# Query tiles split and moved two tiles ahead in the attention phase, with one weight split deferred and new store waits on the shared staging buffer

A Trainium2 kernel in raw Bass, reviewed for correctness before it was run.

## The reference

~~~python
import jax, jax.numpy as jnp
from jax import lax
import numpy as np
D_MODEL = 1024
BATCH = 1
SEQ = 1024
DEPTH = 1
N_HEADS = 8
HEAD_DIM = 64
ATTN_WIDTH = N_HEADS * HEAD_DIM
IDX_HEADS = 8
IDX_DIM = 64
INDEX_TOPK_MAX = 256
CONV_WIDTH = 512
CONV_GROUPS = 8
CONV_K = 3
N_BRANCHES = 2
D_FF = 2816
FFN_CONV_K = 3
Q_BLOCK = 64
EPS = 1e-6
kernel_name = "hybrid_gated_dsa_shortconv_convffn"
SPLIT_SIZES = (
    ATTN_WIDTH,
    ATTN_WIDTH,
    ATTN_WIDTH,
    IDX_HEADS * IDX_DIM,
    IDX_DIM,
    IDX_HEADS,
    CONV_WIDTH,
    CONV_WIDTH,
    CONV_WIDTH,
    N_BRANCHES * D_MODEL,
)
IN_COLS = sum(SPLIT_SIZES)
def rms_norm(x, g):
    xf = x.astype(jnp.float32)
    y = xf * lax.rsqrt(jnp.mean(xf * xf, axis=-1, keepdims=True) + EPS)
    return (y * g.astype(jnp.float32)).astype(x.dtype)
def causal_dwconv(u, w):
    ksz = w.shape[0]
    s = u.shape[1]
    up = jnp.pad(u, ((0, 0), (ksz - 1, 0), (0, 0)))
    y = up[:, 0:s] * w[0]
    for j in range(1, ksz):
        y = y + up[:, j:j + s] * w[j]
    return y
def sparse_attention(q, k, v, iq, ik, iw):
    b, s = q.shape[0], q.shape[1]
    topk = min(INDEX_TOPK_MAX, s // 4)
    nb = s // Q_BLOCK
    scale = HEAD_DIM ** -0.5
    iw = iw.astype(jnp.float32) * (IDX_HEADS ** -0.5) * (IDX_DIM ** -0.5)
    ikf = ik.astype(jnp.float32)
    key_pos = jnp.arange(s)
    def to_blocks(a):
        return a.reshape((b, nb, Q_BLOCK) + a.shape[2:]).swapaxes(0, 1)
    starts = jnp.arange(nb) * Q_BLOCK
    def block(args):
        qb, iqb, iwb, start = args
        qpos = start + jnp.arange(Q_BLOCK)
        causal = key_pos[None, :] <= qpos[:, None]
        dots = jnp.einsum('bqhd,bsd->bqhs', iqb.astype(jnp.float32), ikf)
        score = jnp.einsum('bqhs,bqh->bqs', jax.nn.relu(dots), iwb)
        score = jnp.where(causal[None], score, -jnp.inf)
        top_val, top_idx = lax.top_k(score, topk)
        valid = jnp.isfinite(top_val)
        k_sel = jax.vmap(lambda kb, ib: kb[ib])(k, top_idx)
        v_sel = jax.vmap(lambda vb, ib: vb[ib])(v, top_idx)
        logits = jnp.einsum('bqhd,bqkhd->bqhk', qb, k_sel).astype(jnp.float32) * scale
        logits = jnp.where(valid[:, :, None, :], logits, -jnp.inf)
        p = jax.nn.softmax(logits, axis=-1).astype(v.dtype)
        return jnp.einsum('bqhk,bqkhd->bqhd', p, v_sel)
    out = lax.map(block, (to_blocks(q), to_blocks(iq), to_blocks(iw), starts))
    return out.swapaxes(0, 1).reshape(b, s, N_HEADS * HEAD_DIM)
def setup_inputs(seed: int = 0) -> dict:
    key = jax.random.key(seed)
    ks = jax.random.split(key, 16)
    f32 = jnp.float32
    def nrm(k, shape, scale):
        return jax.random.normal(k, shape, f32) * scale
    return {
        "x": jax.random.normal(ks[0], (BATCH, SEQ, D_MODEL), f32),
        "norm_mix_g": 1.0 + nrm(ks[1], (DEPTH, D_MODEL), 0.02),
        "w_in": nrm(ks[2], (DEPTH, D_MODEL, IN_COLS), D_MODEL ** -0.5),
        "b_gate": nrm(ks[3], (DEPTH, N_BRANCHES * D_MODEL), 0.02),
        "w_attn_out": nrm(ks[4], (DEPTH, ATTN_WIDTH, D_MODEL), ATTN_WIDTH ** -0.5),
        "conv_w": nrm(ks[5], (DEPTH, CONV_K, CONV_WIDTH), CONV_K ** -0.5),
        "w_conv_out": nrm(ks[6], (DEPTH, CONV_WIDTH, D_MODEL), CONV_WIDTH ** -0.5),
        "w_o": nrm(ks[7], (DEPTH, D_MODEL, D_MODEL), D_MODEL ** -0.5),
        "norm_ffn_g": 1.0 + nrm(ks[8], (DEPTH, D_MODEL), 0.02),
        "w_up": nrm(ks[9], (DEPTH, D_MODEL, 2 * D_FF), D_MODEL ** -0.5),
        "ffn_conv_w": nrm(ks[10], (DEPTH, FFN_CONV_K, 2 * D_FF), FFN_CONV_K ** -0.5),
        "w_down": nrm(ks[11], (DEPTH, D_FF, D_MODEL), D_FF ** -0.5),
        "norm_final_g": 1.0 + nrm(ks[12], (D_MODEL,), 0.02),
    }
def reference(x, norm_mix_g, w_in, b_gate, w_attn_out, conv_w, w_conv_out, w_o,
              norm_ffn_g, w_up, ffn_conv_w, w_down, norm_final_g):
    b, s, _ = x.shape
    split_points = list(np.cumsum(SPLIT_SIZES)[:-1])
    h = x
    for l in range(DEPTH):
        xn = rms_norm(h, norm_mix_g[l])
        proj = jnp.einsum('bsd,dc->bsc', xn, w_in[l])
        q, k, v, iq, ik, iw, ch, cb, cc, gates = jnp.split(proj, split_points, axis=-1)
        q = q.reshape(b, s, N_HEADS, HEAD_DIM)
        k = k.reshape(b, s, N_HEADS, HEAD_DIM)
        v = v.reshape(b, s, N_HEADS, HEAD_DIM)
        iq = iq.reshape(b, s, IDX_HEADS, IDX_DIM)
        attn = sparse_attention(q, k, v, iq, ik, iw)
        branch_a = jnp.einsum('bsc,cd->bsd', attn, w_attn_out[l])
        conv = causal_dwconv(cc * ch, conv_w[l])
        branch_c = jnp.einsum('bsc,cd->bsd', cb * conv, w_conv_out[l])
        g = jax.nn.sigmoid(gates + b_gate[l])
        g_a, g_c = jnp.split(g, N_BRANCHES, axis=-1)
        merged = g_a * branch_a + g_c * branch_c
        h = h + jnp.einsum('bsd,de->bse', merged, w_o[l])
        xn2 = rms_norm(h, norm_ffn_g[l])
        up = jnp.einsum('bsd,df->bsf', xn2, w_up[l])
        up = causal_dwconv(up, ffn_conv_w[l])
        gt, val = jnp.split(up, 2, axis=-1)
        h = h + jnp.einsum('bsf,fd->bsd', jax.nn.silu(gt) * val, w_down[l])
    return rms_norm(h, norm_final_g)
_drawn_inputs = setup_inputs
def setup_inputs(seed=0):
    import zlib
    import numpy as np
    out = dict(_drawn_inputs(seed))
    spreads = {}
    factors = {'b_gate': 8.0, 'norm_ffn_g': 4.434, 'norm_final_g': 2.894}
    for name, (base, spread) in spreads.items():
        noise = np.random.default_rng([zlib.crc32(name.encode()), seed]).standard_normal(out[name].shape)
        drawn = base * np.exp(spread * noise) if base else spread * noise
        out[name] = __import__('jax').numpy.asarray(drawn.astype(out[name].dtype))
    for name, factor in factors.items():
        out[name] = (out[name] * factor).astype(out[name].dtype)
    return out
~~~

## The kernel before

This version passed the check below.

Parts that the change does not touch are left out, as marked.

~~~python
from contextlib import ExitStack, contextmanager
import numpy as np
import concourse.bass as bass
from concourse import mybir
P = 128
D = 1024
S = 1024
DT = D // P
ST = S // P
NH = 8
HD = 64
PT_ = NH * HD // P
CW = 512
CT = CW // P
FF = 2816
FT = FF // P
TOPK = 256
EPS = 1e-6
HALF = 512
Q0, K0, V0 = 0, 512, 1024
IQ0, IK0, IW0 = 1536, 2048, 2112
CH0, CB0, CC0, G0 = 2120, 2632, 3144, 3656
PAIRS = ST * PT_
C_IKW = 0
C_IQ = 1
C_CONV = 5
C_GROUP = 17
C_Q = 29
C_K = 33
C_V = 37
C_GA = 41
C_AO = 49
C_WO = 53
C_FF = 61
N_CHUNKS = 127
T_GMIX, T_GFFN, T_GFIN, T_BIAS = 0, 8, 16, 24
T_CONV = 40
T_FCONV = T_CONV + 3 * CT
N_CONST = T_FCONV + 3 * 2 * FT
TAKEN = -3e38
ACAUSAL = -1e38
UNCHOSEN = -2e38
MASKED = -1e30
# ... lines 44 to 51 left out
DOTS = [(t, h) for t in range(2, ST) for h in range(NH)]
DOTS_BEFORE = [[0, 1, 1, 1, 1, 1, 1, 2], *[[1] * DT] * 5]
MIXED = len(DOTS_BEFORE)
# ... lines 55 to 62 left out
def tickets():
# ... lines 64 to 74 left out
    for w in range(PAIRS + 1):
# ... lines 76 to 78 left out
        if w >= 1:
            order += [("o", w - 1)]
        if (w >= 1 and p == 0 and w < PAIRS) or w == PAIRS - 1:
            order += [("sums", t if w == PAIRS - 1 else t - 1)]
    order += [("ao", e) for e in range(DT)] + [("wo", e) for e in range(DT)]
# ... lines 84 to 89 left out
def places(numbers):
    where, held, turn = {}, [0] * 4, 0
    for name in numbers:
        if name[0] == "conv" and name[1] < MIXED:
            pair = name[1] % 2
            turn = 1 - pair
# ... lines 96 to 102 left out
def build(nc, xT, wts, consts, outT, bc_dram, ga_dram):
    f32, f32r = mybir.dt.float32, mybir.dt.float32r
    ALU, ACT = mybir.AluOpType, mybir.ActivationFunctionType
    ds = bass.ds
    U = tickets()
    PLACE = places(U)
    scale = float(HD) ** -0.5
    iw_scale = float(NH) ** -0.5 * float(HD) ** -0.5
    KB = 1024
    base = 16512
    X = base
    Q = X + 64 * KB
    M = Q + 80 * KB
    W = M + 18 * KB
    G = W + 28 * KB
    Z = G + 8 * KB
# ... lines 119 to 127 left out
    small = at("small", [64], f32, Z + 2048)
    iw_tok = at("iw_tok", [ST, NH], f32, Z + 2304)
    negmax = at("negmax", [4], f32, Z + 2560)
    sums = at("sums", [2, NH], f32, Z + 2592)
# ... lines 132 to 136 left out
    x_in = at("x_in", [DT, S], f32, Q)
    nrm_wide = [at("nrm_wide0", [ST, P], f32, M + 2 * KB), at("nrm_wide1", [ST, P], f32, Q + 60 * KB)]
    rrms = [at("rrms0", [S], f32, M + 6 * KB), at("rrms1", [S], f32, Q + 56 * KB)]
    iq_raw = at("iq_raw", [2, S], f32, M + 10 * KB)
# ... lines 141 to 152 left out
    k_lo = at("k_lo", [2, S], f32r, G)
    v_hi = at("v_hi", [ST, NH * HD], f32r, Q + 48 * KB)
    v_lo = at("v_lo", [ST, NH * HD], f32r, Q + 64 * KB)
    mask = at("mask", [ST * (ST + 1) // 2 * P], f32, M)
    qs_twice = at("qs_twice", [2, PT_, 2, P], f32r, X)
    qs_hi = at("qs_hi", [2, PT_, P], f32r, X + 8 * KB)
# ... lines 159 to 161 left out
    rc_tok = at("rc_tok", [2, PT_, P], f32, G + 4 * KB)
    pt_hi = at("pt_hi", [2, ST, 2, P], f32r, X + 32 * KB)
    pt_lo = at("pt_lo", [2, ST, 2, P], f32r, X + 48 * KB)
    at_hi = at("at_hi", [PT_, S], f32r, X + 32 * KB)
    at_lo = at("at_lo", [PT_, S], f32r, X + 48 * KB)
# ... lines 167 to 178 left out
    with ctx:
        pair = [ctx.enter_context(nc.psum_tensor(f"pair{i}", [P, S], f32)) for i in range(4)]
        def sem(name):
            return ctx.enter_context(nc.semaphore(name))
# ... lines 183 to 192 left out
        x_scaled, xn_hi_done = sem("x_scaled"), sem("xn_hi_done")
        xn_lo_done = {"dve": sem("xn_lo_done_dve"), "pool": sem("xn_lo_done_pool")}
        iq_moved = [[sem(f"iq{p}_{what}_moved") for what in ("odd_hi", "odd_lo", "even_lo")] for p in range(PT_)]
        idx_scaled, idx_lo_done = sem("idx_scaled"), sem("idx_lo_done")
# ... lines 197 to 203 left out
        bc_stored = [sem("bc_stored0"), sem("bc_stored1")]
        ga_stored = [sem("ga_stored0"), sem("ga_stored1")]
        k_staged, k_lo_done, v_staged, v_lo_done = sem("k_staged"), sem("k_lo_done"), sem("v_staged"), sem("v_lo_done")
        k_moved = [[sem(f"k{p}_{what}_moved") for what in ("odd_hi", "even_lo", "odd_lo")] for p in range(PT_)]
# ... lines 208 to 219 left out
        result_gained = sem("result_gained")
        result_scaled = {"dve": sem("result_scaled_dve"), "pool": sem("result_scaled_pool")}
        out_stored = [sem("out_stored0"), sem("out_stored1")]
        block = ctx.enter_context(nc.Block())
# ... lines 224 to 227 left out
        def xm_lo(k):
            return xm_lo_parts[k // 4][:, k % 4]
        xn_lo_of = {"dve": [1, 3, 6], "pool": [0, 2, 4, 5, 7]}
        result_of = {"dve": [0, 1, 3, 4, 6, 7], "pool": [2, 5]}
        def psum(name):
            return pair[PLACE[name][0]]
# ... lines 234 to 258 left out
        def _(sp):
# ... lines 260 to 277 left out
            def move_keys(p):
# ... lines 279 to 284 left out
                sp.dma_start(k_even[HD:P], low[0:HD]).then_inc(k_moved[p][1], 16)
            def move_tile_queries(t):
                sp.wait_ge(qs_hi_done, t + 1)
                if t >= 2:
                    wait_output(sp, s_names(PT_ * (t - 1) - 1)[-1])
                for n in range(4):
                    a, half = divmod(n, 2)
                    sp.dma_start(qs_twice[half * HD:half * HD + HD, t % 2, :, a].bitcast(f32),
                                 qs_hi[a * HD:a * HD + HD, t % 2].bitcast(f32)).then_inc(q_moved[t % 2][n], 16)
            for c in range(2, C_AO + 5):
                load_chunk(c)
                if 0 <= c - (C_K + 5) < PT_:
                    move_keys(c - (C_K + 5))
                if c in (6, 7, 8):
                    for p in {6: (0, 1), 7: (2,), 8: (3,)}[c]:
                        move_queries(p)
                j, at_end = divmod(c - (C_GROUP + 2 + 5), 3)
                if at_end == 0 and 0 <= j < 4:
                    for e in (2 * j, 2 * j + 1):
                        sp.wait_ge(bc_done, e + 1)
                        sp.dma_start(bc_dram[e], conv_c[:, 2 + e % 2]).then_inc(bc_stored[e % 2], 16)
                e = c - (C_GA + 5)
                if 0 <= e < DT:
                    wait_evacuated(sp, ("ga", e))
                    sp.dma_start(ga_dram[e], stage[:, e % 2]).then_inc(ga_stored[e % 2], 16)
                    if e == DT - 2:
                        move_tile_queries(0)
            for t in range(1, ST):
                move_tile_queries(t)
            wait_evacuated(sp, s_names(PAIRS - 1)[-1])
            for n in range(2):
                sp.wait_ge(bc_stored[n], 16 * DT // 2)
                sp.wait_ge(ga_stored[n], 16 * DT // 2)
            for e in range(DT):
                if e >= 2:
                    sp.wait_ge(merged, e - 1)
                sp.dma_start(gate_in[:, e % 2, 0], ga_dram[e]).then_inc(gate_loaded[e % 2], 16)
                sp.dma_start(gate_in[:, e % 2, 1], bc_dram[e]).then_inc(gate_loaded[e % 2], 16)
                if e == 1:
                    sp.wait_ge(at_scaled, ST - 1 + PT_)
                    for d in range(DT):
                        sp.dma_start(h[:, d], xT[d]).then_inc(x_loaded[d], 16)
            for c in range(C_AO + 5, C_FF + 6):
                load_chunk(c)
            with sp.Fori(0, 5) as i:
                for n in range(12):
                    load_chunk(C_FF + 6 + n, i)
            for d in range(DT):
                who = "dve" if d in result_of["dve"] else "pool"
                sp.wait_ge(result_scaled[who], result_of[who].index(d) + 1)
                sp.dma_start(outT[d], result[:, d]).then_inc(out_stored[d % 2], 16)
            for n in range(2):
                sp.wait_ge(out_stored[n], 16 * DT // 2)
        @block.tensor
        def _(pe):
# ... lines 340 to 346 left out
            def product(name, slot, blocks, x_h, x_l, each_k=None, between=None, used=None):
# ... lines 348 to 351 left out
                if between is None:
                    for cols in both:
                        for n, b in enumerate(blocks):
                            if each_k is not None and cols == both[0]:
                                each_k(n)
                            last = step(n, b, cols)
                else:
                    for n, b in enumerate(blocks):
# ... lines 360 to 362 left out
                        for cols in both:
                            last = step(n, b, cols)
                        if used is not None and n < len(blocks) - 1:
                            last.then_inc(used, 1)
                last.then_inc(out_ready, 1)
# ... lines 368 to 373 left out
            def norm_sum(n):
# ... lines 375 to 378 left out
                pe.wait_ge(acc_done, DT * (n + 1))
                for t in range(ST):
                    last = nc.tensor.matmul(psum(name)[:, t:t + 1], nrm_acc[:, t * P:(t + 1) * P], ones[:, 0:1],
                                            start=True, stop=True)
                last.then_inc(out_ready, 1)
            def norm_spread(n):
                name = f"n{n}_bc"
                take_pair(name)
                pe.wait_ge(wide_done, n + 1)
                for t in range(ST):
                    last = nc.tensor.transpose(psum(name)[:, t * P:(t + 1) * P], nrm_wide[min(n, 1)][:, t], ident[:])
                last.then_inc(out_ready, 1)
# ... lines 391 to 409 left out
            def xn_ready(k):
                who = "dve" if k in xn_lo_of["dve"] else "pool"
                pe.wait_ge(xn_lo_done[who], xn_lo_of[who].index(k) + 1)
            chunk(C_IQ + 1, [("iq", 1)], *from_xn(), between=lambda n: norm_spread(0) if n == 5 else None)
            chunk(C_IQ + 2, [("iq", 2)], *from_xn())
            take_pair("iw_tok")
            pe.wait_ge(idx_scaled, 1)
            for t in range(ST):
                last = nc.tensor.transpose(psum("iw_tok")[:, t * NH:(t + 1) * NH],
                                           stage[HD:HD + NH, 0, t * P:(t + 1) * P], ident[HD:HD + NH, HD:HD + NH])
# ... lines 420 to 451 left out
            def v_transposes(p):
                take_pair(("vt", p))
                wait_evacuated(pe, ("v", p))
                for t in range(ST):
                    last = nc.tensor.transpose(psum(("vt", p))[:, t * P:(t + 1) * P],
                                               stage[:, 0, t * P:(t + 1) * P], ident[:])
                last.then_inc(out_ready, 1)
            for p in range(PT_):
                chunk(C_V + p, [("v", p)], *from_xn())
                if p:
                    v_transposes(p - 1)
            chunk(C_GA, [("ga", 0)], *from_xn())
            v_transposes(PT_ - 1)
            for e in range(1, DT - 1):
                chunk(C_GA + e, [("ga", e)], *from_xn())
            chunk(C_GA + DT - 1, [("ga", DT - 1)], *from_xn(), between=lambda k: None, used=xn_used)
            def logits(w, a):
                t, p = divmod(w, PT_)
                r = slice(HD * a, HD * a + HD)
                name, c = logits_of(w, a)
                if p == 0 and a == 0:
                    pe.wait_ge(qs_lo_done, t + 1)
                    for s in q_moved[t % 2]:
# ... lines 475 to 520 left out
            for w in range(PAIRS + 1):
                if w < PAIRS and wide(w):
                    for a in range(2):
                        transpose_probs(w, a)
# ... lines 525 to 531 left out
                if w >= 1:
                    probs_times_v(w - 1)
                if w >= 1 and w % PT_ == 0 and w < PAIRS:
                    reciprocals(w // PT_ - 1)
                if w == PAIRS - 1:
                    reciprocals(ST - 1)
            for j in range(4):
                chunk(C_AO + j, [("ao", 2 * j), ("ao", 2 * j + 1)], lambda k: at_hi[:, k], lambda k: at_lo[:, k],
# ... lines 540 to 543 left out
            def up(g, m, c, more=None, laps=0):
                chunk(c + m, [("up", g, m)], lambda k: xm_hi[:, k], xm_lo,
                      each_k=(lambda k: pe.wait_ge(gained_lo, DT + k + 1)) if g == 0 and m == 0 else None,
                      lap=more, laps_psum=laps)
            def down(g, c, more=None, laps=0):
# ... lines 549 to 567 left out
        def _(act):
            A = nc.scalar
# ... lines 570 to 583 left out
            def spread(n):
                wait_output(act, f"n{n}_bc")
                A.copy(rrms[min(n, 1)][:], psum(f"n{n}_bc")[:]).then_inc(freed(f"n{n}_bc"), 1)
            def after(c):
                split(c + 2)
            split(0)
            act.wait_ge(const_in, 16)
            for d in range(DT):
# ... lines 592 to 594 left out
                if d == 0:
                    split(1)
            after(C_IKW)
            act.wait_ge(acc_done, DT)
            A.copy(stage[0:HD + NH, 0], psum("ikw")[0:HD + NH]).then_inc(freed("ikw"), 1)
            wait_output(act, ("iq", 0))
            A.copy(stage[:, 1], psum(("iq", 0))[:]).then_inc(freed(("iq", 0)), 1)
            after(C_IQ)
            sqrt(0)
            spread(0)
            after(C_IQ + 1)
            act.wait_ge(idx_scaled, 1)
            A.copy(ik_hi[0:HD], stage[0:HD, 0]).then_inc(ik_hi_done, 1)
# ... lines 608 to 613 left out
            for p in range(1, PT_):
# ... lines 615 to 622 left out
                if p == 2:
                    after(C_IQ + p)
                wait_evacuated(act, ("iq", p))
                A.copy(iq_both[:, 2 * p], iq_raw[:, p % 2]).then_inc(iq_hi_done, 1)
            def relu(t, hh):
# ... lines 628 to 631 left out
                A.activation(rel[:, hh % 2, 0:n], psum(name)[:, 0:n], ACT.Relu).then_inc(freed(name), 1)
            after(C_IQ + PT_ - 1)
            def conv_hi(p):
                act.wait_ge(conv_step, 5 * (p + 1))
                A.copy(cv_hi[:, p], conv_b[:, p]).then_inc(conv_hi_done, 1)
            for n in range(3 * CT):
# ... lines 638 to 641 left out
                A.copy((conv_h, conv_c, conv_b)[which][:, p], psum(("conv", n))[:]).then_inc(freed(("conv", n)), 1)
                after(C_CONV + n)
                if n in (8, 11):
                    conv_hi((n - 8) // 3)
            for j in range(4):
                for n in range(2):
# ... lines 648 to 653 left out
                    A.activation(conv_c[:, n], psum(("gc", e))[:], ACT.Sigmoid,
                                 bias=const[:, T_BIAS + DT + e:T_BIAS + DT + e + 1]).then_inc(freed(("gc", e)), 1)
                    after(C_GROUP + 3 * j + n)
                    if j == 0 and n == 0:
                        conv_hi(2)
                        conv_hi(3)
                for n in range(2):
# ... lines 661 to 664 left out
                    A.copy(conv_c[:, 2 + n], psum(("co", e))[:]).then_inc(freed(("co", e)), 1)
                after(C_GROUP + 3 * j + 2)
            for p in range(PT_):
                wait_output(act, ("q", p))
# ... lines 669 to 671 left out
                A.copy(q_raw[:, p], psum(("q", p))[:]).then_inc(freed(("q", p)), 1)
                after(C_Q + p)
            for p in range(PT_):
                wait_output(act, ("k", p))
# ... lines 676 to 679 left out
                A.copy(k_both[:, 2 * p], psum(("k", p))[:]).then_inc(freed(("k", p)), 1)
                after(C_K + p)
            def v_split(p):
                wait_output(act, ("vt", p))
# ... lines 684 to 688 left out
                        act.wait_ge(s, 16)
                A.copy(stage[:, 1], psum(("vt", p))[:]).then_inc(v_staged, 1)
                A.copy(v_hi[:, :, p * P:(p + 1) * P], src).then_inc(freed(("vt", p)), 1)
            for p in range(PT_):
                wait_output(act, ("v", p))
                if p == 0:
                    for s in k_moved[2]:
                        act.wait_ge(s, 16)
                else:
                    wait_output(act, ("vt", p - 1))
                A.copy(stage[:, 0], psum(("v", p))[:]).then_inc(freed(("v", p)), 1)
                after(C_V + p)
                if p:
                    v_split(p - 1)
            def q_split(t):
                if t >= 2:
                    for s in q_moved[t % 2]:
                        act.wait_ge(s, 16 * (t // 2))
                    act.wait_ge(qs_lo_done, t - 1)
                A.copy(qs_hi[:, t % 2], q_raw[:, :, t * P:(t + 1) * P]).then_inc(qs_hi_done, 1)
            for e in range(DT):
                if e == 1:
                    v_split(PT_ - 1)
                    act.wait_ge(v_lo_done, PT_)
                if e == DT - 1:
                    act.wait_ge(xn_used, 4)
                    q_split(0)
                wait_output(act, ("ga", e))
                if e == 0:
                    wait_output(act, ("vt", PT_ - 1))
                if e >= 2:
                    act.wait_ge(ga_stored[e % 2], 16 * (e // 2))
                A.activation(stage[:, e % 2], psum(("ga", e))[:], ACT.Sigmoid,
                             bias=const[:, T_BIAS + e:T_BIAS + e + 1]).then_inc(freed(("ga", e)), 1)
                after(C_GA + e)
            def exponentials(w, a):
                t, p = divmod(w, PT_)
                x = probs[:, w % 2, a, 0:(t + 1) * P]
                if wide(w) or a == 1:
                    wait_evacuated(act, logits_of(w, a)[0])
                else:
                    act.wait_ge(first_max_done, w + 1)
                if t >= 2 and p == 0 and a == 0:
                    act.wait_ge(recip_done, t - 1)
                k, c = 2 * (w % 2) + a, 2 * p + a
                A.activation(x, x, ACT.Exp, scale=-1.0, bias=negmax[:, k:k + 1],
                             accum_out=sums[:, t % 2, c:c + 1]).then_inc(exp_done, 1)
            def probs_hi(name):
                w, src, place = transposed(name)
                wait_output(act, name)
                if w >= 2:
                    wait_output(act, ("o", w - 2))
                A.copy(place(pt_hi), src).then_inc(pt_hi_done, 1)
            def outputs(w):
                t, p = divmod(w, PT_)
                name = ("o", w)
                wait_output(act, name)
                cols = slice(t * P, (t + 1) * P)
                A.copy(q_raw[0:HD, p, cols], psum(name)[0:HD, 0:P])
                A.copy(q_raw[HD:P, p, cols], psum(name)[HD:P, P:2 * P]).then_inc(freed(name), 1)
            def reciprocals(t):
                wait_output(act, ("sums", t))
                if t >= 2:
                    act.wait_ge(at_scaled, t - 1)
                A.copy(rc_tok[:, t % 2].rearrange("p a b -> p (a b)"),
                       psum(("sums", t))[:, 0:PT_ * P]).then_inc(freed(("sums", t)), 1)
            def attention_hi(p):
                act.wait_ge(at_scaled, ST + p)
                A.copy(at_hi[:, p], q_raw[:, p]).then_inc(at_hi_done, 1)
            exponentials(0, 0)
            exponentials(0, 1)
            for w in range(PAIRS + 2):
                if w >= 2:
                    outputs(w - 2)
                if w == PAIRS:
                    reciprocals(ST - 1)
                    attention_hi(0)
                    attention_hi(1)
                if PT_ <= w < PAIRS and w % PT_ == 1:
                    reciprocals(w // PT_ - 1)
                names = pt_names(w) if w < PAIRS else []
                for n in range(2):
                    if n < len(names):
                        probs_hi(names[n])
                    if w + 1 < PAIRS:
                        exponentials(w + 1, n)
                if w % PT_ == 0 and w // PT_ + 1 < ST:
                    q_split(w // PT_ + 1)
            attention_hi(2)
            attention_hi(3)
            for e in range(DT):
                act.wait_ge(merged, e + 1)
                A.copy(mg_hi[:, e], stage[:, e % 2]).then_inc(mg_hi_done, 1)
                if e % 2:
                    after(C_AO + e // 2)
            def h_ready(e):
                wait_evacuated(act, ("wo", e))
                if e == 0:
                    act.wait_ge(mg_lo_done, DT)
            for d in range(DT):
                after_c = C_WO + d
                wait_output(act, ("wo", d))
                split(after_c + 2)
                h_ready(d)
                gained(d, h, T_GFFN, xm_hi)
                square(1, d, h)
            def tap2(g, m, col, laps=0):
                if g == 0 and m == 0:
                    act.wait_ge(first_up_scaled, 1)
                else:
                    wait_evacuated(act, ("up", g, m), laps)
                A.activation(ff_t[:, m], up_out[:, m % 2], ACT.Copy, scale=const[:, col]).then_inc(tap2_done, 1)
            def ffn_group(g, c, first=False, i=None):
                j = 0 if i is None else i
                lap = i
                groups = g + 2 * j
                for m in range(4):
                    if not first and m in (1, 3):
                        act.wait_ge(u_lo_done, 2 * groups - 1 + m // 2)
                    if not first and m in (0, 2):
                        act.wait_ge(silu_done, 2 * groups - 1 + m // 2)
                    col = T_FCONV + 12 * g + 3 * m + 2
                    col = slice(col, col + 1) if i is None else ds(col + 24 * i, 1)
                    wait_output(act, ("up", g, m), 24 * j)
                    if first and m == 0:
                        A.copy(up_out[:, 0], psum(("up", 0, 0))[:]).then_inc(freed(("up", 0, 0)), 1)
                        split(c + 2)
# ... lines 816 to 818 left out
                        spread(1)
                    elif not (first and m == 1):
                        split(c + m + 2, lap)
                    tap2(g, m, col, 6 * j)
# ... lines 823 to 851 left out
        def _(pool):
            G_ = nc.gpsimd
            def lo(c, lap=None):
                pool.wait_ge(w_hi_done, c + 1 + (0 if lap is None else 12 * lap))
                G_.tensor_tensor(w_lo[:, c % 2], w_raw[:, c % 3], w_hi[:, c % 2].bitcast(f32),
                                 ALU.subtract).then_inc(w_lo_done, 1)
            G_.memset(ident[:], 0.0).then_inc(ident_zero, 1)
            G_.memset(ones[:], 1.0).then_inc(fixed_ready, 1)
            G_.memset(mask[:, 0:mask_at(2)], 0.0).then_inc(ident_zero, 1)
            pool.wait_ge(ident_zero, 2)
            G_.affine_select(out=ident[:], in_=ident[:], compare_op=ALU.not_equal, fill=1.0, base=0,
                             pattern=[[-1, P]], channel_multiplier=1).then_inc(fixed_ready, 1)
# ... lines 864 to 868 left out
            for c in range(C_CONV + 1):
                lo(c)
            for d in xn_lo_of["pool"]:
                pool.wait_ge(xn_hi_done, d + 1)
                G_.tensor_tensor(xn_lo[:, d], x_in[:, d], xn_hi[:, d].bitcast(f32),
                                 ALU.subtract).then_inc(xn_lo_done["pool"], 1)
            def causal(t):
                pool.wait_ge(score_step, NH * (t - 1))
                diag = mask[:, mask_at(t) + t * P:mask_at(t + 1)]
                G_.affine_select(out=diag, in_=diag, compare_op=ALU.is_ge, fill=ACAUSAL, base=0,
                                 pattern=[[-1, P]], channel_multiplier=1).then_inc(causal_done, 1)
            for c in range(C_CONV + 1, C_GROUP + 4):
                lo(c)
                if C_CONV + 2 <= c < C_CONV + ST:
                    causal(c - C_CONV)
                if c in (C_CONV + 10, C_CONV + 13, C_GROUP + 2):
                    for p in {C_CONV + 10: (0,), C_CONV + 13: (1,), C_GROUP + 2: (2, 3)}[c]:
                        pool.wait_ge(conv_hi_done, p + 1)
                        G_.tensor_tensor(cv_lo[:, p], conv_b[:, p], cv_hi[:, p].bitcast(f32),
                                         ALU.subtract).then_inc(conv_lo_done, 1)
            for j in range(4):
                lo(C_GROUP + 3 * j + 4)
                for n in range(2):
                    e = 2 * j + n
                    wait_evacuated(pool, ("gc", e))
                    wait_evacuated(pool, ("co", e))
                    G_.tensor_tensor(conv_c[:, 2 + n], conv_c[:, 2 + n], conv_c[:, n],
                                     ALU.mult).then_inc(bc_done, 1)
                if j < 3:
                    lo(C_GROUP + 3 * j + 5)
                    lo(C_GROUP + 3 * j + 6)
            for c in range(C_GROUP + 14, C_K + 2):
                lo(c)
            for p in range(PT_):
                lo(C_K + p + 2)
                pool.wait_ge(k_staged, p + 1)
                wait_evacuated(pool, ("k", p))
                G_.tensor_tensor(k_lo[:, p % 2], stage[:, p % 2], k_both[:, 2 * p].bitcast(f32),
                                 ALU.subtract).then_inc(k_lo_done, 1)
            def v_lo_part(p):
                pool.wait_ge(v_staged, p + 1)
                wait_evacuated(pool, ("vt", p))
                G_.tensor_tensor(v_lo[:, :, p * P:(p + 1) * P],
                                 stage[:, 1].rearrange("p (t c) -> p t c", c=P),
                                 v_hi[:, :, p * P:(p + 1) * P].bitcast(f32), ALU.subtract).then_inc(v_lo_done, 1)
            for p in range(PT_):
                lo(C_V + p + 2)
                if p:
                    v_lo_part(p - 1)
            lo(C_GA + 2)
            v_lo_part(PT_ - 1)
            for c in range(C_GA + 3, C_AO + 2):
                lo(c)
            def widen(t):
                pool.wait_ge(recip_done, t + 1)
                if t >= 2:
                    wait_output(pool, ("sums", t - 2))
                G_.tensor_copy(rc_wide[:, t % 2].rearrange("p a (b c) -> p (a b) c", c=HD),
                               recips[:, t % 2].unsqueeze(2).to_broadcast([P, NH, HD])).then_inc(rc_widened, 1)
            def scale_outputs(t, pairs=slice(0, PT_)):
                wait_evacuated(pool, ("sums", t))
                for p in range(pairs.start, pairs.stop):
                    wait_evacuated(pool, ("o", PT_ * t + p))
                x = q_raw[:, pairs, t * P:(t + 1) * P]
                G_.tensor_tensor(x, x, rc_tok[:, t % 2, pairs], ALU.mult).then_inc(at_scaled, 1)
            for t in range(ST):
                widen(t)
                if t:
                    scale_outputs(t - 1)
            for p in range(PT_):
                scale_outputs(ST - 1, slice(p, p + 1))
            for c in range(C_AO + 2, C_FF + 6):
                lo(c)
            def u_lo_part(g, a, n):
                pool.wait_ge(u_hi_done, n)
                G_.tensor_tensor(u_lo[:, (g + 1) % 2, a], ff_t[:, 2 * a + 1], u_hi[:, (g + 1) % 2, a].bitcast(f32),
                                 ALU.subtract).then_inc(u_lo_done, 1)
            u_lo_part(0, 0, 1)
            u_lo_part(0, 1, 2)
            with pool.Fori(0, 5) as i:
                for n in range(2):
                    g = 1 + n
                    for m in range(6):
# ... lines 952 to 954 left out
                        if m == 3:
                            u_lo_part(g, 1, 4 * i + 2 * g + 2)
            for n, d in enumerate(result_of["pool"]):
                pool.wait_ge(result_gained, d + 1)
                wait_evacuated(pool, "n2_bc")
                G_.tensor_tensor(result[:, d], result[:, d], rrms[1][:], ALU.mult).then_inc(result_scaled["pool"], 1)
        @block.vector
        def _(dve):
            V = nc.vector
# ... lines 964 to 978 left out
            def norm_rms(n):
# ... lines 980 to 982 left out
                if n:
                    dve.wait_ge(wide_done, n)
                V.tensor_scalar(v, psum(a)[:, 0:ST], 1.0 / D, EPS, ALU.mult, ALU.add).then_inc(freed(a), 1)
                wait_evacuated(dve, a)
                V.tensor_copy(t, v).then_inc(var_done, 1)
# ... lines 988 to 995 left out
                else:
                    wait_output(dve, f"n{n - 1}_bc")
                V.tensor_copy(nrm_wide[min(n, 1)][:], y.unsqueeze(2).to_broadcast([P, ST, P])).then_inc(wide_done, 1)
            def gained_low(n, d, src, g0, lo_part, hi):
                dve.wait_ge(gained_hi, DT * n + d + 1)
# ... lines 1001 to 1053 left out
            wait_output(dve, "iw_tok")
            V.tensor_scalar(iw_tok[:].rearrange("p t h -> p (t h)"), psum("iw_tok")[:, 0:ST * NH], iw_scale, None,
                            ALU.mult).then_inc(freed("iw_tok"), 1)
            scale_iq(3)
# ... lines 1058 to 1095 left out
            ROUNDS = TOPK // 8
# ... lines 1097 to 1108 left out
            choose(4)
            for t in range(5, ST):
                topk_rounds(t, ROUNDS)
                choose(t)
            dve.wait_ge(mask_done, ST - 2)
            def q_split(t):
                dve.wait_ge(qs_hi_done, t + 1)
                if t >= 2:
                    wait_output(dve, s_names(PT_ * (t - 1) - 1)[-1])
                V.tensor_tensor(qs_lo[:, t % 2], q_raw[:, :, t * P:(t + 1) * P], qs_hi[:, t % 2].bitcast(f32),
                                ALU.subtract).then_inc(qs_lo_done, 1)
            def masked_max(w, a):
                t = w // PT_
                n = (t + 1) * P
                name, cols = logits_of(w, a)
                wait_output(dve, name)
                if w >= 2:
                    wait_output(dve, pt_names(w - 2)[a if wide(w - 2) else 0])
                k = 2 * (w % 2) + a
                ins = V.tensor_tensor_reduce(out=probs[:, w % 2, a, 0:n], in0=psum(name)[:, cols],
                                             in1=mask[:, mask_at(t):mask_at(t + 1)], scale=-scale, scalar=3e38,
                                             op0=ALU.add, op1=ALU.min, accum_out=negmax[:, k:k + 1])
                if wide(w) or a == 1:
                    ins.then_inc(freed(name), 1)
                else:
                    ins.then_inc(first_max_done, 1)
            def probs_lo(name):
                w, src, place = transposed(name)
                dve.wait_ge(pt_hi_done, pt_number[name])
                V.tensor_tensor(place(pt_lo), src, place(pt_hi).bitcast(f32), ALU.subtract).then_inc(freed(name), 1)
            q_split(0)
            for w in range(2):
                for a in range(2):
                    masked_max(w, a)
            for w in range(PAIRS):
                t, p = divmod(w, PT_)
                if p == PT_ - 1:
                    dve.wait_ge(exp_done, NH * (t + 1))
                    if t >= 2:
                        dve.wait_ge(rc_widened, t - 1)
                    V.reciprocal(recips[:, t % 2], sums[:, t % 2]).then_inc(recip_done, 1)
                for a in range(2):
                    if a < len(pt_names(w)):
                        probs_lo(pt_names(w)[a])
                    if w + 2 < PAIRS:
                        masked_max(w + 2, a)
                if p == 0 and t + 1 < ST:
                    q_split(t + 1)
            for p in range(PT_):
                dve.wait_ge(at_hi_done, p + 1)
                V.tensor_tensor(at_lo[:, p], q_raw[:, p], at_hi[:, p].bitcast(f32), ALU.subtract).then_inc(at_lo_done, 1)
            def merge_lo(e):
                dve.wait_ge(mg_hi_done, e + 1)
                V.tensor_tensor(mg_lo[:, e], stage[:, e % 2], mg_hi[:, e].bitcast(f32),
                                ALU.subtract).then_inc(mg_lo_done, 1)
            for e in range(DT):
                wait_output(dve, ("ao", e))
                if e >= 2:
                    dve.wait_ge(mg_lo_done, e - 1)
                dve.wait_ge(gate_loaded[e % 2], 32 * (e // 2 + 1))
                V.tensor_tensor(stage[:, e % 2], psum(("ao", e))[:], gate_in[:, e % 2, 0],
                                ALU.mult).then_inc(freed(("ao", e)), 1)
                wait_evacuated(dve, ("ao", e))
                V.tensor_tensor(stage[:, e % 2], stage[:, e % 2], gate_in[:, e % 2, 1], ALU.add).then_inc(merged, 1)
                if e:
                    merge_lo(e - 1)
            merge_lo(DT - 1)
            def add_to_h(name, e, more=0):
                wait_output(dve, name, more)
                V.tensor_tensor(h[:, e], psum(name)[:], h[:, e], ALU.add).then_inc(freed(name), 1)
            for e in range(DT):
                dve.wait_ge(x_loaded[e], 32)
                add_to_h(("wo", e), e)
                if e:
                    gained_low(1, e - 1, h, T_GFFN, xm_lo(e - 1), xm_hi)
# ... lines 1184 to 1265 left out
def kernel(**inputs):
# ... lines 1267 to 1282 left out
    ins = [nc.dram_tensor(n, v.shape, f32, kind="ExternalInput").ap() for n, v in arrays.items()]
    out = nc.dram_tensor("outT_dram", (DT, P, S), f32, kind="ExternalOutput").ap()
    bc_dram = nc.dram_tensor("bc_dram", (DT, P, S), f32, kind="Internal").ap()
    ga_dram = nc.dram_tensor("ga_dram", (DT, P, S), f32, kind="Internal").ap()
# ... lines 1287 to 1291 left out
~~~

## The change

The change prepares the queries of attention tiles 1 to 7 earlier. Tiles 0 and 1 are split into high and low parts and copied into `qs_twice` before attention starts, and tile t+2 is prepared while the third pair of tile t is in progress. The weight split that follows the last gate chunk moves behind the first two exponentials, so that softmax work begins sooner. The last gate store now sits behind the early query copies on the sync queue, so the first writers of `rc_tok` and `rc_wide` wait explicitly for the gate stores.

~~~diff
--- before.py
+++ after.py
@@ -308,9 +308,10 @@
                     wait_evacuated(sp, ("ga", e))
                     sp.dma_start(ga_dram[e], stage[:, e % 2]).then_inc(ga_stored[e % 2], 16)
                     if e == DT - 2:
                         move_tile_queries(0)
-            for t in range(1, ST):
+                        move_tile_queries(1)
+            for t in range(2, ST):
                 move_tile_queries(t)
             wait_evacuated(sp, s_names(PAIRS - 1)[-1])
             for n in range(2):
                 sp.wait_ge(bc_stored[n], 16 * DT // 2)
@@ -712,16 +713,18 @@
                     act.wait_ge(v_lo_done, PT_)
                 if e == DT - 1:
                     act.wait_ge(xn_used, 4)
                     q_split(0)
+                    q_split(1)
                 wait_output(act, ("ga", e))
                 if e == 0:
                     wait_output(act, ("vt", PT_ - 1))
                 if e >= 2:
                     act.wait_ge(ga_stored[e % 2], 16 * (e // 2))
                 A.activation(stage[:, e % 2], psum(("ga", e))[:], ACT.Sigmoid,
                              bias=const[:, T_BIAS + e:T_BIAS + e + 1]).then_inc(freed(("ga", e)), 1)
-                after(C_GA + e)
+                if e < DT - 1:
+                    after(C_GA + e)
             def exponentials(w, a):
                 t, p = divmod(w, PT_)
                 x = probs[:, w % 2, a, 0:(t + 1) * P]
                 if wide(w) or a == 1:
@@ -747,8 +750,10 @@
                 A.copy(q_raw[0:HD, p, cols], psum(name)[0:HD, 0:P])
                 A.copy(q_raw[HD:P, p, cols], psum(name)[HD:P, P:2 * P]).then_inc(freed(name), 1)
             def reciprocals(t):
                 wait_output(act, ("sums", t))
+                if t == 0:
+                    act.wait_ge(ga_stored[1], 16 * DT // 2)
                 if t >= 2:
                     act.wait_ge(at_scaled, t - 1)
                 A.copy(rc_tok[:, t % 2].rearrange("p a b -> p (a b)"),
                        psum(("sums", t))[:, 0:PT_ * P]).then_inc(freed(("sums", t)), 1)
@@ -756,8 +761,9 @@
                 act.wait_ge(at_scaled, ST + p)
                 A.copy(at_hi[:, p], q_raw[:, p]).then_inc(at_hi_done, 1)
             exponentials(0, 0)
             exponentials(0, 1)
+            after(C_GA + DT - 1)
             for w in range(PAIRS + 2):
                 if w >= 2:
                     outputs(w - 2)
                 if w == PAIRS:
@@ -771,10 +777,10 @@
                     if n < len(names):
                         probs_hi(names[n])
                     if w + 1 < PAIRS:
                         exponentials(w + 1, n)
-                if w % PT_ == 0 and w // PT_ + 1 < ST:
-                    q_split(w // PT_ + 1)
+                if w % PT_ == 2 and w // PT_ + 2 < ST:
+                    q_split(w // PT_ + 2)
             attention_hi(2)
             attention_hi(3)
             for e in range(DT):
                 act.wait_ge(merged, e + 1)
@@ -920,8 +926,10 @@
             for c in range(C_GA + 3, C_AO + 2):
                 lo(c)
             def widen(t):
                 pool.wait_ge(recip_done, t + 1)
+                if t == 0:
+                    pool.wait_ge(ga_stored[0], 16 * DT // 2)
                 if t >= 2:
                     wait_output(pool, ("sums", t - 2))
                 G_.tensor_copy(rc_wide[:, t % 2].rearrange("p a (b c) -> p (a b) c", c=HD),
                                recips[:, t % 2].unsqueeze(2).to_broadcast([P, NH, HD])).then_inc(rc_widened, 1)
@@ -1136,8 +1144,9 @@
                 w, src, place = transposed(name)
                 dve.wait_ge(pt_hi_done, pt_number[name])
                 V.tensor_tensor(place(pt_lo), src, place(pt_hi).bitcast(f32), ALU.subtract).then_inc(freed(name), 1)
             q_split(0)
+            q_split(1)
             for w in range(2):
                 for a in range(2):
                     masked_max(w, a)
             for w in range(PAIRS):
@@ -1151,10 +1160,10 @@
                     if a < len(pt_names(w)):
                         probs_lo(pt_names(w)[a])
                     if w + 2 < PAIRS:
                         masked_max(w + 2, a)
-                if p == 0 and t + 1 < ST:
-                    q_split(t + 1)
+                if p == 2 and t + 2 < ST:
+                    q_split(t + 2)
             for p in range(PT_):
                 dve.wait_ge(at_hi_done, p + 1)
                 V.tensor_tensor(at_lo[:, p], q_raw[:, p], at_hi[:, p].bitcast(f32), ALU.subtract).then_inc(at_lo_done, 1)
             def merge_lo(e):
~~~

## The check

The check is the build for the chip, then a run in the instruction-level simulator with its race detector on. The run must end, and the outputs must be finite and agree with the reference within bounds. The ways it can end:

A. it passes
B. a data race: two accesses to the same memory (SBUF, PSUM or DRAM) that nothing orders, a PSUM bank conflict among them
C. a semaphore race: a wait that different increments can meet, or an increment or clear that is not ordered with a wait and can change what the wait sees
D. deadlock or hang: instructions wait on each other for ever, whether the build finds the cycle, the simulator stops, or the run times out
E. NaN or inf turns up in an output or on the way
F. wrong values: finite, but they differ from the reference by more than the check allows
G. a read of memory that was never written or still holds another tile's data, or an access out of bounds
H. the build refuses the kernel: no space, an operand or instruction that the hardware rules do not allow, or a check of the builder such as low-precision accumulation
I. the chip stops the program with an error

## The review, before the run

Elided declarations are inferred from the layout arithmetic. `stage` must occupy the 8 KB at G, as `k_lo` does. `rc_tok` at G+4 KB then covers `stage[:, 1]`, and `rc_wide` covers `stage[:, 0]`.

**Early writes over xn.** `qs_twice` takes X to X+8 KB, `qs_hi` takes the next 4 KB, and `qs_lo` presumably the 4 KB after that. These are blocks 0 to 3 of `xn_hi`, at 4 KB each. `act.wait_ge(xn_used, 4)` precedes both splits, and the last gate chunk runs block by block. All slot-1 writes therefore lie in released blocks. SP and DVE inherit the order through `qs_hi_done >= 2`. Safe.

**Reuse of query slots.**
- `q_split(t+2)` on ACT runs at w = 4t+2, after both `exponentials(4t+3, n)`, so every logit of tile t is finished.
- It also waits for `q_moved[t % 2]` at 16·((t+2)//2) and for `qs_lo_done >= t+1`. Both readers of the old `qs_hi` are covered.
- SP and DVE still wait on `s_names(PT_ * (t - 1) - 1)[-1]` before overwriting `qs_twice` and `qs_lo`. Safe.

**Counts.** Splits 0 and 1 come up front. Then w = 2, 6, …, 22 give tiles 2 to 7 on ACT, and `p == 2 and t + 2 < ST` gives the same six on DVE. SP moves 0 and 1, then `range(2, ST)`. That is eight on each engine, in the same order. Tiles 0 and 1 use different `q_moved` parities. The move of tile 2 needs `qs_hi_done >= 3`, which follows ACT's own wait on the old count, so no increment overtakes a wait.

**Deadlock through the weight pipeline.** This place deserves the least trust.
- Deferring `after(C_GA + DT - 1)` puts `split(50)` behind `exponentials(0, 1)`.
- Pool's `lo(50)` waits for that split. SP's `load_chunk(53)` refills `w_raw` slot 2, so it should wait for `lo(50)`.
- The store of gate 7 follows `load_chunk(53)` on SP, so it is delayed until after the first exponentials.
- Those exponentials need logits 0, which need `q_moved[0]` and `qs_lo_done`, and they stand behind gate 7's sigmoid on ACT. Both moves are issued at e = 6, before `load_chunk(53)`. ACT releases gate 7 after waiting only for `ga_stored[1] >= 48`, from stores 1, 3 and 5.
- The new waits come later: `reciprocals(0)` runs at w = 5, and `widen(0)` follows `lo(50)` on Pool. No cycle.

**Deadlock in the attention loop.** DVE at w = 2 runs `masked_max(4, a)` before `q_split(2)`. Logits 4 belong to tile 1, whose low part and moves are already done. ACT reaches `q_split(2)` once `exponentials(3, 1)` finishes, which needs `masked_max(3, 1)` from DVE's w = 1. Logits 8 need tile 2, prepared at w = 2. This is the same pattern as before, shifted by two pairs.

**Staging buffer.** The tile 1 moves now precede gate store 7, so `q_moved[1]` can no longer imply that store. The new waits replace it. `ga_stored[1]` receives stores 1, 3, 5, 7 = 64, and `ga_stored[0]` receives 0, 2, 4, 6 = 64. Both equal `16 * DT // 2`. Later `rc_tok` and `rc_wide` writes follow on the same engines. Stores sharing a semaphore are never in flight together, because sigmoid e waits for store e−2. The Trainium skill's DMA page says one queue does not order completions, so explicit waits are the right tool.

**Deferred split.** It still follows `wait_output(act, ("ga", e))` for e = 7, so chunk 48 has released `w_hi` and `w_lo` slot 0. Split 51 comes only in the merge loop, so `w_hi_done` stays in order.

**q_raw.** `outputs` overwrites tile t only after its logits, which need `qs_lo_done >= t+1`. Safe.

**PSUM and numerics.** Tickets, pair placement and arithmetic are unchanged. No new unwritten read appears.

The remaining risk is in elided lines, such as an extra wait in `load_chunk` or `split`, or an aliased buffer.

A 0.84, B 0.07, C 0.02, D 0.04, E 0.005, F 0.015, G 0.005, H 0.003, I 0.002.

Forecast: A

## The result

The version passed the check.

## An earlier try

An earlier version of this change failed with a data race:

~~~text
RaceCondition: Single-core race (core 0)
WRITE(rc_tok_92) without proper synchronization with prior op READ(stage_52) that updates ga_stored1 to 64, but this WRITE only waited on ga_stored1 >= 48. The prior op is SDMA packets on HWDGE queue of SP (qSPDynamicHW) engines 0,1,2,3,4,5,6,7,8,9,10,11,12,13,14,15 (#110 on engine 0).
Prior Instruction I-311 :  SP DMACopy wait:S[evacuated1]>=17 out=[dt.float32@ga_dram_set+917504:[[1024, 128], [1, 1024]]] in=[dt.float32@stage_52_set+1024:[[2048, 128], [1, 1024]]] queue=qSPDynamicHW mode=Copy oob_is_err=True cce_op=AluOpType.bypass single_packet=False ant_dge_precooked=True  update:S[ga_stored1]+=16
Current Instruction I-6950 : ACT TensorCopy wait:S[out_ready]>=125 out=[dt.float32@rc_tok_92_set:[[1024, 128], [1, 512]]] in=[dt.float32@pair2_set:[[1024, 128], [1, 512]]]  update:S[evacuated2]++1
~~~

From that version to this one:

~~~diff
--- before.py
+++ after.py
@@ -745,18 +745,20 @@
             def outputs(w):
                 t, p = divmod(w, PT_)
                 name = ("o", w)
                 wait_output(act, name)
                 cols = slice(t * P, (t + 1) * P)
                 A.copy(q_raw[0:HD, p, cols], psum(name)[0:HD, 0:P])
                 A.copy(q_raw[HD:P, p, cols], psum(name)[HD:P, P:2 * P]).then_inc(freed(name), 1)
             def reciprocals(t):
                 wait_output(act, ("sums", t))
+                if t == 0:
+                    act.wait_ge(ga_stored[1], 16 * DT // 2)
                 if t >= 2:
                     act.wait_ge(at_scaled, t - 1)
                 A.copy(rc_tok[:, t % 2].rearrange("p a b -> p (a b)"),
                        psum(("sums", t))[:, 0:PT_ * P]).then_inc(freed(("sums", t)), 1)
             def attention_hi(p):
                 act.wait_ge(at_scaled, ST + p)
                 A.copy(at_hi[:, p], q_raw[:, p]).then_inc(at_hi_done, 1)
             exponentials(0, 0)
             exponentials(0, 1)
@@ -919,18 +921,20 @@
                 lo(C_V + p + 2)
                 if p:
                     v_lo_part(p - 1)
             lo(C_GA + 2)
             v_lo_part(PT_ - 1)
             for c in range(C_GA + 3, C_AO + 2):
                 lo(c)
             def widen(t):
                 pool.wait_ge(recip_done, t + 1)
+                if t == 0:
+                    pool.wait_ge(ga_stored[0], 16 * DT // 2)
                 if t >= 2:
                     wait_output(pool, ("sums", t - 2))
                 G_.tensor_copy(rc_wide[:, t % 2].rearrange("p a (b c) -> p (a b) c", c=HD),
                                recips[:, t % 2].unsqueeze(2).to_broadcast([P, NH, HD])).then_inc(rc_widened, 1)
             def scale_outputs(t, pairs=slice(0, PT_)):
                 wait_evacuated(pool, ("sums", t))
                 for p in range(pairs.start, pairs.stop):
                     wait_evacuated(pool, ("o", PT_ * t + p))
                 x = q_raw[:, pairs, t * P:(t + 1) * P]
~~~

## Which parts matter

Each of these was run through the same check:

- the change without its part at lines 312 to 312 (from `for t in range(1, ST):`) of the kernel before: passed the check
- the change without its part at lines 751 to 751 (from `if t >= 2:`) of the kernel before: failed with a data race ("RaceCondition: Single-core race (core 0) / WRITE(rc_tok_92) without proper synchronization with prior op READ(stage_52) that updates ga_stored1 to 64, but this WRITE only waited on ga_stored1 >= 48. The prior op is SDMA packets on HWDGE queue of SP (qSPDynamicHW) engines 0,1,2,3,4,5,6,7,8,9,10,11,12,13,14,15 (#110 on engine 0). / Prior Instruction I-311 :  SP DMACopy wait:S[evacuated1]>=17 out=[dt.float32@ga_dram_set+917504:[[1024, 128], [1, 1024]]] in=[dt.float32@stage_52_set+1024:[[2048, 128], [1, 1024]]] queue=qSPDynamicHW mode=Copy oob_is_err=True cc")
- the change without its part at lines 924 to 924 (from `if t >= 2:`) of the kernel before: passed the check

## Why

**Gate store 7 against `rc_tok`.** This place decides the case, and two failing runs show it.
- The race message gives the destination of the reading DMA as `ga_dram_set+917504`. One gate tile is 128·1024 elements, so 917504 is 7 tiles and the store is gate 7. It reads `stage_52_set+1024`, which is `stage[:, 1]`.
- The write is the copy into `rc_tok` inside `reciprocals`, at offset 0. It is therefore slot 0, and t = 0 is the first trip that writes there.
- Stores 1, 3 and 5 bring `ga_stored[1]` to 48, and store 7 brings it to 64. ACT's sigmoid for e = 7 waits only for 48.
- `act.wait_ge(ga_stored[1], 16 * DT // 2)` raises the wait to 64, so the store has finished reading. Later `rc_tok` writes follow on the same engine, so `if t == 0` is enough.
- Without this line, both the earlier try and the left-out run raced with "only waited on ga_stored1 >= 48".

**Why the kernel before needed no such wait.** There, `move_tile_queries(1)` came after store 7 on SP's queue, and PE waits for `q_moved[t % 2]` before the logits of tile 1. The Trainium skill's DMA page says that within one queue of one engine a later descriptor's completion means earlier ones have finished reading. A wait for tile 1's moves thus probably covered store 7's read. The change puts those moves ahead of store 7. Restoring the old place of the moves and also dropping the wait is not run.

**Gate store 6 against `rc_wide`.** `pool.wait_ge(ga_stored[0], 16 * DT // 2)` also reaches its target: stores 0, 2, 4 and 6 give 64. The run without it passed, so this check does not need it. A likely reason is that SP issues store 6 just before `move_tile_queries(0)`. Then `widen(0)` waits for `recip_done`, which follows all eight exponentials of tile 0, which follow logits that waited for `q_moved[0]`. The declaration of `rc_wide` is left out, so it is not settled whether it overlaps `stage[:, 0]` at all.

**The early move of tile 1.** The run without that part passed. The move's place is therefore not needed for correctness once the explicit wait exists.

**Query slots.** Each producer handles eight tiles in order. ACT and DVE do 0 and 1 first, then tiles 2 to 7 at w = 2, 6, …, 22. `q_split(2)` waits for `q_moved[0]` at 16 and `qs_lo_done >= 1`, which covers the printed readers of `qs_hi` slot 0. SP and DVE also wait for the old tile's last logits with `s_names(PT_ * (t - 1) - 1)[-1]`. For tile 2 their wait on `qs_hi_done >= 3` already implies this, because ACT issues `q_split(2)` after `exponentials(3, 1)` has waited for the last logits of tile 0. Dropping the `s_names` wait is not run.

**Early writes over xn.** `act.wait_ge(xn_used, 4)` stands before both splits, so slot 1 inherits it. The declared sizes fit four released 4 KB blocks if `qs_lo` follows `qs_hi`. With that layout, a `q_split(1)` placed above that wait could write into blocks still being read (not run).

**Progress.** `split(50)` now follows `exponentials(0, 1)`, so `load_chunk(53)` and store 7 behind it may be late. The first exponentials need neither, since the moves of tiles 0 and 1 were issued at e = 6. The passing run confirms that no cycle exists. The contents of `split` and `load_chunk` are left out, so the slot argument there is inferred.

## On a chip

The DMA page of the Trainium skill says that a full completion count means all data has landed, so the order against both gate stores does not rest on queue order alone. Whether the earlier splits and the deferred weight split save any time on a chip is shown by nothing printed here.

## The review in hindsight

The forecast was right. The deciding step was the staging-buffer paragraph: it saw that tile 1's moves now precede gate store 7, "so `q_moved[1]` can no longer imply that store", and counted both new waits to 64. The race without the `ga_stored[1]` wait bears this out.

There is one flaw. "The new waits replace it" groups both waits, though only the `ga_stored[1]` wait stands in for an order that the change took away. Store 6 is issued before `move_tile_queries(0)` and its place did not change; the run without the `ga_stored[0]` wait passed. The reason given, that one queue does not order completions, is true. It leaves out that the hazard is a write after a DMA read, and that the page that was cited does order earlier reads within one queue of one engine.

The review also gave least trust to the weight pipeline. Of the three parts that were left out one at a time, the one whose removal breaks the check is the wait in `reciprocals`.

## What to carry to other kernels

When a DMA is moved ahead of another on the same queue, list every wait on the moved one that also covered the other. Then find, on each engine, the first writer that reuses the other's source buffer and compare the semaphore value it has waited for with the value after the last transfer; here that was 48 against 64. Waits added in pairs need not both decide a check, so trace each to its own transfer and its place in the queue. A later DMA's completion covers an earlier DMA's read only on the engines and queue that both use, so a passing run is no reason by itself to drop the explicit wait.
